# A change to a kernel

A Trainium2 kernel in raw Bass. Each change is traced through the code before it is run; then its result is given, and at the end why.

## The inputs

From the reference program:

~~~python
D_MODEL = 2048
BATCH = 1
SEQ = 256
DEPTH = 1
CHUNK = 64
N_META = 16
LEFT_PAD = CHUNK - N_META
Q_BLOCK = 128
MLA_HEADS = 16
Q_LORA = 512
KV_LORA = 512
QK_NOPE = 128
QK_ROPE = 64
V_HEAD = 128
MLA_WIDTH = MLA_HEADS * V_HEAD
MLA_SCALE = (QK_NOPE + QK_ROPE) ** -0.5
RET_HEADS = 8
RET_DK = 256
RET_DV = 256
RET_WIDTH = RET_HEADS * RET_DV
ROPE_BASE = 10000.0
IN_SIZES = (Q_LORA, KV_LORA, QK_ROPE, RET_HEADS * RET_DK, RET_HEADS * RET_DK, RET_WIDTH, RET_WIDTH, D_MODEL, D_MODEL)
IN_WIDTH = sum(IN_SIZES)
N_GROUPS = 4
EXPERTS_PER_GROUP = 8
N_EXPERTS = N_GROUPS * EXPERTS_PER_GROUP
TOP_K = 2
D_FF_EXPERT = 512
MOE_BLOCK = 128
ALPHA = (2.0 * DEPTH) ** 0.25
BETA = (8.0 * DEPTH) ** -0.25
LN_EPS = 1e-5
kernel_name = 'hybrid_mla_retention_hmoe_deepnorm'
_drawn_inputs = setup_inputs
def setup_inputs(seed: int = 0) -> dict:
    key = jax.random.key(seed)
    ks = jax.random.split(key, 24)
    f32 = jnp.float32
    def nrm(k, shape, scale):
        return jax.random.normal(k, shape, f32) * scale
    return {
        'x': nrm(ks[0], (BATCH, SEQ, D_MODEL), 1.0),
        'meta': nrm(ks[1], (N_META, D_MODEL), 1.0),
        'ln_in_g': 1.0 + nrm(ks[2], (D_MODEL,), 0.02),
        'ln_in_b': nrm(ks[3], (D_MODEL,), 0.02),
        'w_in': nrm(ks[4], (DEPTH, D_MODEL, IN_WIDTH), D_MODEL ** -0.5),
        'w_uq': nrm(ks[5], (DEPTH, Q_LORA, MLA_HEADS * (QK_NOPE + QK_ROPE)), Q_LORA ** -0.5),
        'w_ukv': nrm(ks[6], (DEPTH, KV_LORA, MLA_HEADS * (QK_NOPE + V_HEAD)), KV_LORA ** -0.5),
        'cq_g': 1.0 + nrm(ks[7], (DEPTH, Q_LORA), 0.02),
        'ckv_g': 1.0 + nrm(ks[8], (DEPTH, KV_LORA), 0.02),
        'ret_gn_g': 1.0 + nrm(ks[9], (DEPTH, RET_WIDTH), 0.02),
        'w_pa': nrm(ks[10], (DEPTH, MLA_WIDTH, D_MODEL), BETA * MLA_WIDTH ** -0.5),
        'w_pb': nrm(ks[11], (DEPTH, RET_WIDTH, D_MODEL), BETA * RET_WIDTH ** -0.5),
        'w_out': nrm(ks[12], (DEPTH, D_MODEL, D_MODEL), BETA * D_MODEL ** -0.5),
        'ln1_g': 1.0 + nrm(ks[13], (DEPTH, D_MODEL), 0.02),
        'ln1_b': nrm(ks[14], (DEPTH, D_MODEL), 0.02),
        'w_group': nrm(ks[15], (DEPTH, D_MODEL, N_GROUPS), D_MODEL ** -0.5),
        'b_group': nrm(ks[16], (DEPTH, N_GROUPS), 0.01),
        'w_expert': nrm(ks[17], (DEPTH, D_MODEL, N_EXPERTS), D_MODEL ** -0.5),
        'b_expert': nrm(ks[18], (DEPTH, N_EXPERTS), 0.01),
        'w1': nrm(ks[19], (DEPTH, N_EXPERTS, D_MODEL, D_FF_EXPERT), D_MODEL ** -0.5),
        'w3': nrm(ks[20], (DEPTH, N_EXPERTS, D_MODEL, D_FF_EXPERT), D_MODEL ** -0.5),
        'w2': nrm(ks[21], (DEPTH, N_EXPERTS, D_FF_EXPERT, D_MODEL), BETA * D_FF_EXPERT ** -0.5),
        'ln2_g': 1.0 + nrm(ks[22], (DEPTH, D_MODEL), 0.02),
        'ln2_b': nrm(ks[23], (DEPTH, D_MODEL), 0.02),
    }
def setup_inputs(seed=0):
    import zlib
    import numpy as np
    out = dict(_drawn_inputs(seed))
    spreads = {}
    factors = {'w_uq': 2.671,
     'cq_g': 8.0,
     'ckv_g': 8.0,
     'ret_gn_g': 32.166,
     'b_expert': 16.603,
     'ln2_g': 22.495,
     'ln2_b': 22.981,
     'b_group': 40.806}
    for name, (base, spread) in spreads.items():
        noise = np.random.default_rng([zlib.crc32(name.encode()), seed]).standard_normal(out[name].shape)
        drawn = base * np.exp(spread * noise) if base else spread * noise
        out[name] = __import__('jax').numpy.asarray(drawn.astype(out[name].dtype))
    for name, factor in factors.items():
        out[name] = (out[name] * factor).astype(out[name].dtype)
    return out
~~~

## The kernel

This version passes the check below. Parts that the changes do not touch are left out, as marked.

~~~python
from contextlib import ExitStack
import concourse.bass as bass
from concourse import mybir
F32 = mybir.dt.float32
F32R = mybir.dt.float32r
I32 = mybir.dt.int32
U32 = mybir.dt.uint32
ALU = mybir.AluOpType
ACT = mybir.ActivationFunctionType
AXX = mybir.AxisListType.X
P = 128
D_MODEL = 2048
KD = D_MODEL // P
N_META = 16
SEQ = 256
TT = SEQ // P
# ... lines 17 to 32 left out
N_GROUPS, PER_GROUP = 4, 8
N_EXP = N_GROUPS * PER_GROUP
FF = 512
KF = FF // P
SLOTS = 64
# ... lines 38 to 42 left out
HELD = 4
# ... lines 44 to 46 left out
N_KV = N_KR + 1
N_Q = N_KV + MLA_PAIRS
# ... lines 49 to 54 left out
def need(eng, sem, value):
    if not isinstance(value, int) or value > 0:
        eng.wait_ge(sem, value)
class Chain:
    def __init__(self, eng, sem):
        self.eng, self.sem, self.count, self.shift = eng, sem, 0, 0
# ... lines 61 to 69 left out
def moe_trunk(nc, ins, out):
    ctx = ExitStack()
    base = (nc.sbuf_base + 63) // 64 * 64
    end = nc.sbuf_usable_end
    def place(name, shape, at, dtype=F32):
        size = 4
        for s in shape[1:]:
            size *= s
        assert base + at + size <= end, (name, base + at + size, end)
        return nc.alloc_sbuf_tensor_at(name, shape, dtype, offset=base + at)
    def sem(name):
        return ctx.enter_context(nc.semaphore(name))
    with ctx:
# ... lines 83 to 135 left out
        K0 = 204800
# ... lines 137 to 163 left out
        ps = ctx.enter_context(nc.psum_tensor("ps", [P, 8, 512], F32))
# ... lines 165 to 235 left out
        def rows(w, u, c0, width=512):
            return w[512 * u:512 * (u + 1), bass.ds(c0, width)].rearrange("(k p) n -> p k n", p=P)
        def unit_view(t, slot, width=512):
            return t[:, slot, 0:4 * width].rearrange("p (k n) -> p k n", k=4)
        CONSTS = [(lng[:, :], ins["ln_in_g"]), (lnb[:, :], ins["ln_in_b"]), (ones[:, :], ins["ones"])]
        LATE = [(cg[:, 0, :], ins["cq_g"]), (cg[:, 1, :], ins["ckv_g"]), (rot[:, :], ins["rot"]),
# ... lines 242 to 248 stand in the diff
        OUTSIDE = 4 * SCRATCH_ROWS
        RING_AT = (32768, 49152, 0, 16384, 114688, 163840)
        raw2 = [place(f"raw2_{i}", [P, 2, U], at) for i, at in enumerate(RING_AT)]
        wl2 = [place(f"wl2_{i}", [P, 2, U], at, F32R) for i, at in enumerate(RING_AT)]
        wh2 = place("wh2", [P, HELD, U], 65536, F32R)
        xs = place("xs", [P, TT, KD, P], 98304)
        xg = place("xg", [P, 2, KD, 2, 2 * SLOTS], 131072, F32R)
        yt = place("yt", [P, KD, SEQ], 115712)
        hx = place("hx", [P, KF, 2 * SLOTS], 180224, F32R)
# ... lines 258 to 260 left out
        wr = place("wr", [P, KD, N_GROUPS + N_EXP], 199680)
        g1t = place("g1t", [P, KD], 201984)
        b1t = place("b1t", [P, KD], 202048)
        lgt = place("lgt", [N_GROUPS + N_EXP, SEQ], 199680)
        gwr = place("gwr", [P, KD, N_GROUPS + N_EXP], 202112)
        wsum = place("wsum", [P, 2, N_GROUPS + N_EXP], 204416)
        wsumb = place("wsumb", [P, 2, N_GROUPS + N_EXP], K0 + 3968)
        lraw = place("lraw", [P, TT, N_GROUPS + N_EXP], K0 + 4256)
# ... lines 269 to 273 left out
        ln2g = place("ln2g", [P, D_MODEL], RING_AT[2])
        ln2b = place("ln2b", [P, D_MODEL], RING_AT[2] + 8192)
        M0 = 183296
        ab = place("ab", [P, 2, FF], M0)
# ... lines 278 to 285 stand in the diff
        wt = place("wt", [P, TT, N_EXP], M0 + 10048)
        asg = place("asg", [P, TT, N_EXP], M0 + 10304)
        lg = place("lg", [P, TT, N_GROUPS + N_EXP], M0 + 10560)
        r1 = place("r1", [P, TT, N_EXP], M0 + 10848)
        r2 = place("r2", [P, TT, N_EXP], M0 + 11104)
        oh1 = place("oh1", [P, TT, N_EXP], M0 + 11360)
        rs = place("rs", [P, 24], M0 + 11616)
        oh2 = place("oh2", [P, TT, N_EXP], K0 + 4736)
        ohg = place("ohg", [P, TT, N_GROUPS], K0 + 4992)
        eg = place("eg", [P, TT, N_GROUPS], K0 + 5056)
        ex = place("ex", [P, TT, 2], K0 + 5120)
        gmask = place("gmask", [P, TT, N_GROUPS], K0 + 4608)
        hx2 = place("hx2", [P, KF, 2 * SLOTS], M0 + 10048, F32R)
        slots2 = place("slots2", [P, 2 * SLOTS], K0 + 2560)
        before = place("before", [P, P], K0 + 3072)
        fold = place("fold", [P, SLOTS], K0 + 3584)
        order = place("order", [P, N_EXP], K0 + 3840)
        brt = place("brt", [P, N_GROUPS + N_EXP], K0 + 7616)
# ... lines 304 to 321 left out
        s_lgt = sem("s_lgt")
        s_lgc = sem("s_lgc")
# ... lines 324 to 328 left out
        s_mxr = sem("s_mxr")
# ... lines 330 to 335 left out
        s_ac = sem("s_ac")
        s_bc = sem("s_bc")
# ... lines 338 to 344 stand in the diff
        s_hxl = sem("s_hxl")
        s_pg = sem("s_pg")
        s_gt = sem("s_gt")
        s_xg = sem("s_xg")
        s_xgl = sem("s_xgl")
# ... lines 350 to 357 left out
        s_stc = sem("s_stc")
# ... lines 359 to 369 left out
        s_mean = sem("s_mean")
        s_sq2 = sem("s_sq2")
# ... lines 372 to 384 stand in the diff
            return raw2[x % RING2 // 2][:, x % 2, :]
        def wl_of(turn, x):
# ... lines 387 to 391 left out
        def body(first):
            return [*range(4), *range(4, 20)] if first else [*range(-4, 20)]
# ... lines 394 to 402 stand in the diff
        def sync_experts(sp):
            def load(turn, x, to, src):
# ... lines 405 to 411 left out
                elif n < 10:
                    sp.wait_ge(s_lgt, 1)
                else:
                    sp.wait_ge(s_xs, TT)
                sp.dma_start(to, src).then_inc(s_raw2[x % RING2 // LOAD2], 16)
            def up(turn, x, w, e):
                v = w[bass.ds(e, 1), :, :].rearrange("a (p k) n -> p (a k) n", p=P)
                for u in (0, 2):
                    to = raw2[(x + u) % RING2 // 2]
                    load(turn, x + u, to[:, :, :].rearrange("p s (k n) -> p (s k) n", k=4), v[:, 4 * u:4 * u + 8, :])
            def down(turn, x, e):
                v = w2[bass.ds(e, 1), :, :].rearrange("a (p c) n -> p (a c) n", p=P)
                for c in (0, 2):
                    load(turn, x + c, raw2[(x + c) % RING2 // 2][:, :, :], v[:, c:c + 2, :])
            def pair(turn, p, first=False, last=False):
# ... lines 427 to 431 left out
                if last:
# ... lines 433 to 437 left out
            def one_round(turn, rounds):
# ... lines 439 to 443 left out
                sp.wait_ge(s_all, rounds)
# ... lines 445 to 459 left out
            sp.dma_start(ln2g[:, :], ins["ln2_g"].broadcast_to([P, D_MODEL])).then_inc(s_ln2, 16)
            sp.dma_start(ln2b[:, :], ins["ln2_b"].broadcast_to([P, D_MODEL])).then_inc(s_ln2b, 16)
# ... lines 462 to 467 left out
        def stage_constants(pool):
            pool.wait_ge(s_m, 9)
            for dst, src in ((ln1g[:, :], ins["ln1_g"].broadcast_to([P, D_MODEL])),
# ... lines 471 to 475 left out
                             (slots2[:, :], ins["slots"]), (before[:, :], ins["before"]),
# ... lines 477 to 483 left out
        def pool_experts(pool):
            def scatter(filled, par):
                pool.wait_ge(s_h1, TT)
                pool.wait_ge(s_ye[par], filled)
                pool.indirect_dma_start(yscr[:, :], bass.IndirectOffsetOnAxis(dest[0:SLOTS, par:par + 1], 0),
# ... lines 489 to 495 left out
            def rows_there(rounds):
                for par in range(2):
                    pool.wait_ge(s_scat[par], 16 * PAIRS * rounds - 16)
                if not isinstance(rounds, int):
                    pool.wait_ge(s_used2, 24 * PAIRS * rounds - 4)
# ... lines 501 to 508 left out
                    rows_there(r + 2)
        def scalar_experts(act):
            def hi(turn, x):
                if whole(turn, x):
                    return
                landed2(act, turn, x)
                if isinstance(turn, int) and 24 * turn + x <= HELD:
                    act.wait_ge(s_wused, N_UNITS)
                else:
                    done(act, turn, x - HELD)
                nc.scalar.activation(wh2[:, x % HELD, :], raw_of(turn, x), ACT.Copy).then_inc(s_wh2, 1)
            def gathered(g, par, q, bank=None):
                act.wait_ge(s_gt, GQ * g + q + 1)
                nc.scalar.activation(xg[:, par, 4 * q:4 * q + 4, :, 0:SLOTS],
                                     ps[:, bank or 7 - q % 2, :].rearrange("p (k a s) -> p k a s", k=4, a=2),
                                     ACT.Copy).then_inc(s_xg, 1)
            def copy_up(turn, x, j, v):
                done(act, turn, x)
                need(act, s_hm, j)
                nc.scalar.activation(ab[:, v, :].rearrange("q (c p) -> q c p", c=KF),
                                     ps[:, v, :].rearrange("q (p c) -> q c p", c=KF),
# ... lines 530 to 536 stand in the diff
                r = own_rows(par)
                nc.scalar.activation(yall[r, :].rearrange("p (b c) -> p b c", b=4), ps[r, 2:6, :],
                                     ACT.Copy, scale=wsc[r, par:par + 1]).then_inc(s_yc, 1)
            def last_outputs(turn):
                for c in range(2):
                    b = LAST_BANK[2 * c]
                    if c == 0:
                        done(act, turn, 23)
                        need(act, s_scat[1], 16 * turn)
                    h = slice(D_MODEL // 2 * c, D_MODEL // 2 * (c + 1))
                    r = own_rows(1)
                    nc.scalar.activation(yall[r, h].rearrange("p (b c) -> p b c", b=2), ps[r, b:b + 2, :],
                                         ACT.Copy, scale=wsc[r, 1:2]).then_inc((s_yh, s_yc)[c], 1)
            def pair(turn, par, first=False, early=None, last=False, rounds=None):
                for x in body(first):
                    k = step(x, first)
                    if k == 11:
                        copy_up(turn, x, 2 * turn, 1)
                    if k == (19 if last else 23):
                        copy_up(turn, x, 2 * turn + 1, 1)
                    if x + HELD != HELD or not early:
# ... lines 558 to 563 stand in the diff
                        sigmoid(2 * turn - 1)
                    if k == 3:
# ... lines 566 to 568 left out
                    if k == 12 and not early:
                        sigmoid(2 * turn)
                    if k == 15:
                        copy_up(turn, x, 2 * turn + 1, 0)
                    if k == (23 if last else 19):
# ... lines 574 to 579 stand in the diff
                    if k in (1, 10) and last:
                        nc.scalar.activation(xn[:, k % 2, :].rearrange("q (p k) -> q k p", k=KD),
                                             xs[:, k % 2, :, :], ACT.Copy).then_inc(s_own, 1)
                    for q in range(GQ):
                        if k == (G_FIRST if first else G_AT)[q] and not last:
                            gathered(turn + 1, 1 - par, q)
            def one_round(turn, rounds, early=None):
                if not early:
                    for q in range(GQ):
                        gathered(turn, 0, q)
                    for x in range(HELD):
                        hi(turn, x)
                pair(turn, 0, first=True, early=early)
# ... lines 593 to 597 left out
                pair(turn + PAIRS - 1, 1, last=True, rounds=rounds)
                last_outputs(turn + PAIRS - 1)
            def weights_exp():
                for n in range(2):
# ... lines 602 to 608 stand in the diff
                                     ACT.Copy).then_inc(s_xs, 1)
            hi(0, 3)
            for q in range(GQ):
                if q == 2:
                    hi(0, 4)
                gathered(0, 0, q, FIRST_BANK[q])
            one_round(0, 1, early=weights_exp)
            act.wait_ge(s_nx, 1)
            more = act.value_load(nxi[0:1, 0:1], min_val=0, max_val=ROUNDS - 1)
            with act.If(more > 0):
# ... lines 619 to 625 left out
        def vector_experts(dve, own):
# ... lines 627 to 641 left out
            def gathered_rest(g, par, q, bank=None):
                dve.wait_ge(s_xg, GQ * g + q + 1)
                k = slice(4 * q, 4 * q + 4)
                nc.vector.tensor_tensor(xg[:, par, k, :, SLOTS:2 * SLOTS],
                                        ps[:, bank or 7 - q % 2, :].rearrange("p (k a s) -> p k a s", k=4, a=2),
                                        xg[:, par, k, :, 0:SLOTS].bitcast(F32), ALU.subtract).then_inc(s_xgl, 1)
            def lo(turn, x):
                if whole(turn, x):
                    return
                dve.wait_ge(s_wh2, split_units(turn, x) + 1)
                nc.vector.tensor_tensor(wl_of(turn, x), raw_of(turn, x), wh2[:, x % HELD, :].bitcast(F32),
                                        ALU.subtract).then_inc(s_wl2, 1)
            for t in range(TT):
                stream(t)
            def b3(v, n):
                return v.unsqueeze(2).broadcast_to([P, TT, n])
            def first_max(values, n, oh, tmp, top):
                own.after(nc.vector.tensor_reduce(top, values, AXX, ALU.max))
                own.after(nc.vector.tensor_tensor(tmp, values, b3(top, n), ALU.is_ge))
                own.after(nc.vector.scalar_tensor_tensor(tmp, tmp, -64.0, order[:, 0:n].unsqueeze(1).broadcast_to([P, TT, n]),
                                                         ALU.mult, ALU.add))
                own.after(nc.vector.tensor_reduce(top, tmp, AXX, ALU.min))
                own.after(nc.vector.tensor_tensor(oh, tmp, b3(top, n), ALU.is_equal))
            G, E = N_GROUPS, N_EXP
# ... lines 666 to 677 left out
            own.after(nc.vector.tensor_tensor(r1[:, :, 0:G], gl, brt[:, 0:G].unsqueeze(1).broadcast_to([P, TT, G]), ALU.add))
            first_max(r1[:, :, 0:G], G, ohg[:, :, :], r2[:, :, 0:G], rs[:, 0:2])
            own.after(nc.vector.tensor_scalar(gmask[:, :, :], ohg[:, :, :], -1.0, 1e30, ALU.add, ALU.mult))
            own.after(nc.vector.tensor_tensor(r1[:, :, :], el, brt[:, G:G + E].unsqueeze(1).broadcast_to([P, TT, E]), ALU.add))
            r14 = r1[:, :, :].rearrange("p t (g e) -> p t g e", g=G)
            own.after(nc.vector.tensor_tensor(r14, r14, gmask[:, :, :].unsqueeze(3).broadcast_to([P, TT, G, PER_GROUP]), ALU.add))
            first_max(r1[:, :, :], E, oh1[:, :, :], r2[:, :, :], rs[:, 8:10])
            own.after(nc.vector.scalar_tensor_tensor(r1[:, :, :], oh1[:, :, :], -4e30, r1[:, :, :], ALU.mult, ALU.add))
            first_max(r1[:, :, :], E, oh2[:, :, :], r2[:, :, :], rs[:, 8:10])
# ... lines 687 to 689 left out
            own.after(nc.vector.tensor_scalar(r1[:, :, :], asg[:, :, :], -1000.0, 1000.0, ALU.mult, ALU.add))
            dve.wait_ge(s_rank, 1)
# ... lines 692 to 712 stand in the diff
                dve.wait_ge(s_mxr, 1)
                for k, oh in enumerate((oh1, oh2)):
                    own.after(nc.vector.tensor_tensor(r2[:, :, :], oh[:, :, :], el, ALU.mult))
                    own.after(nc.vector.tensor_reduce(rs[:, 10 + 2 * k:12 + 2 * k], r2[:, :, :], AXX, ALU.add))
                own.after(nc.vector.tensor_tensor(rs[:, 14:16], rs[:, 10:12], rs[:, 12:14], ALU.max))
                nc.vector.tensor_tensor(ex[:, :, 0], rs[:, 10:12], rs[:, 14:16], ALU.subtract)
                nc.vector.tensor_tensor(ex[:, :, 1], rs[:, 12:14], rs[:, 14:16], ALU.subtract).then_inc(s_r1, 1)
            def combine_weights():
                dve.wait_ge(s_mxt, 1)
                own.after(nc.vector.tensor_reduce(nxf[:, 0:1], ps[0:1, 5, 0:P], AXX, ALU.max))
                own.after(nc.vector.tensor_scalar(nxf[:, 1:2], nxf[:, 0:1], float(SLOTS), None, ALU.is_gt))
                own.after(nc.vector.scalar_tensor_tensor(nxf[:, 2:3], nxf[:, 0:1], float(2 * SLOTS), nxf[:, 1:2], ALU.is_gt, ALU.add))
                own.after(nc.vector.scalar_tensor_tensor(nxf[:, 3:4], nxf[:, 0:1], float(3 * SLOTS), nxf[:, 2:3], ALU.is_gt, ALU.add))
                nc.vector.tensor_copy(nxi[:, 0:1], nxf[:, 3:4]).then_inc(s_nx, 1)
                dve.wait_ge(s_r2, 2)
                own.after(nc.vector.tensor_reduce(rs[:, 4:6], eg[:, :, :], AXX, ALU.add))
                own.after(nc.vector.tensor_tensor(r2[:, :, 0:G], eg[:, :, :], ohg[:, :, :], ALU.mult))
                own.after(nc.vector.tensor_reduce(rs[:, 6:8], r2[:, :, 0:G], AXX, ALU.add))
                own.after(nc.vector.reciprocal(rs[:, 4:6], rs[:, 4:6]))
                own.after(nc.vector.tensor_tensor(rs[:, 6:8], rs[:, 6:8], rs[:, 4:6], ALU.mult))
                own.after(nc.vector.tensor_tensor(rs[:, 16:18], ex[:, :, 0], ex[:, :, 1], ALU.add))
                own.after(nc.vector.reciprocal(rs[:, 16:18], rs[:, 16:18]))
                own.after(nc.vector.tensor_tensor(rs[:, 16:18], rs[:, 16:18], rs[:, 6:8], ALU.mult))
                own.after(nc.vector.tensor_tensor(ex[:, :, :], ex[:, :, :], b3(rs[:, 16:18], 2), ALU.mult))
                own.after(nc.vector.tensor_tensor(wt[:, :, :], oh1[:, :, :], ex[:, :, 0:1].broadcast_to([P, TT, E]), ALU.mult))
                own.after(nc.vector.tensor_tensor(r2[:, :, :], oh2[:, :, :], ex[:, :, 1:2].broadcast_to([P, TT, E]), ALU.mult))
                own.after(nc.vector.tensor_tensor(wd[:, :, :, 0], wt[:, :, :], r2[:, :, :], ALU.add))
                dve.wait_ge(s_tok, 1)
                own.after(nc.vector.scalar_tensor_tensor(wd[:, :, :, 1], oh2[:, :, :], float(SEQ),
                                                         tokm[:, :].unsqueeze(2).broadcast_to([P, TT, E]),
                                                         ALU.mult, ALU.add))
# ... lines 744 to 770 stand in the diff
            def choices(t, rounds):
                for r in range(2):
                    dve.wait_ge(s_y[2 * t + r], 16 * rounds)
                nc.vector.tensor_tensor(acc[:, t, :], acc[:, t, :], yrow[:, t, 1, :], ALU.add).then_inc(s_yy, 1)
            def last_rest(turn, rounds):
                for c in range(2):
                    dve.wait_ge((s_yh, s_yc)[c], (rounds, 2 * turn + 2)[c])
# ... lines 778 to 788 left out
            def pair(turn, p, par, first=False, early=None, last=False):
                for x in body(first):
                    k = step(x, first)
# ... lines 792 to 822 stand in the diff
                        lo(turn, x)
                pair(turn, 0, 0, first=True, early=early)
                if early:
# ... lines 826 to 830 left out
                pair(turn + PAIRS - 1, PAIRS - 1, 1, last=True)
                choices(0, rounds)
                last_rest(turn + PAIRS - 1, rounds)
                choices(1, rounds)
                return more if early else None
            more = one_round(0, 1, early=(exponents, combine_weights))
            with dve.If(more > 0):
                with dve.Fori(0, more) as r:
                    nc.vector.tensor_scalar_add(rk_[:, :, :], rk_[:, :, :], -float(SLOTS)).then_inc(s_next, 1)
# ... lines 840 to 883 left out
        def tensor_experts(pe, turn_stream, logits):
            for j in range(4):
                turn_stream(j)
            def keep_warm(count, bank=4):
                for _ in range(count):
                    nc.tensor.matmul(ps[:, bank, 0:P], ones[:, :], ident[:, :], start=True, stop=True, skip_group_check=True)
# ... lines 890 to 892 left out
            pe.wait_ge(s_lgc, 1)
            for t in range(TT):
                m = nc.tensor.transpose(ps[:, 1, (N_GROUPS + N_EXP) * t:(N_GROUPS + N_EXP) * (t + 1)],
                                        lgt[:, P * t:P * (t + 1)], ident[0:N_GROUPS + N_EXP, 0:N_GROUPS + N_EXP])
# ... lines 897 to 900 left out
                keep_warm(1)
            pe.wait_ge(s_asg, 1)
# ... lines 903 to 918 stand in the diff
                raw = whole(turn, x)
                if raw:
# ... lines 921 to 924 left out
                for i, (o, s, c) in enumerate(pairs_):
# ... lines 926 to 929 left out
                    else:
                        nc.tensor.matmul(o, s, wh2[:, x % HELD, c:c + 512], start=st, stop=False, skip_group_check=True)
# ... lines 932 to 934 left out
            def up(turn, x, u, v, par, a):
                o = ps[:, v, :]
# ... lines 937 to 943 stand in the diff
                for s, v in waits:
                    need(pe, s, v)
                for v in range(2):
                    for f in range(KF):
                        c = SLOTS * (4 * v + f)
# ... lines 949 to 955 stand in the diff
                for x in body(first):
                    k = step(x, first)
                    j = 2 * turn
                    if early and k < 4:
                        pe.wait_ge(s_xgl, k + 1)
                    elif k == 0:
                        pe.wait_ge(s_xgl, GQ * turn + GQ)
                    if k == 0:
                        need(pe, s_ac, j)
                    if early and k == 8:
                        pe.wait_ge(s_mxr, 1)
                        nc.tensor.transpose(ps[0:1, 5, 0:P], rs[:, 18:19], ident[:, :]).then_inc(s_mxt, 1)
                    if k == 16 and early:
# ... lines 969 to 972 left out
                    if k == 8:
                        need(pe, s_bc, j)
                    if k == 12:
                        pe.wait_ge(s_ac, j + 1)
                    if k == (20 if last else 16):
                        pe.wait_ge(s_hxl, j + 1)
                        need(pe, s_ye[1], turn)
                    if k == (16 if last else 20):
# ... lines 981 to 984 left out
                    elif k < 8 or (20 <= k if last else 16 <= k < 20):
# ... lines 986 to 988 left out
                    elif k < 16:
                        up(turn, x, u, 0, par, 1)
# ... lines 991 to 1014 stand in the diff
                                     start=True, stop=False, skip_group_check=True)
            def last_pair_back(t):
                for c in range(4):
                    nc.tensor.matmul(ps[:, FINAL_BANK[t][c], :], selt[:, P * t:P * (t + 1)], yall[:, 512 * c:512 * (c + 1)],
                                     start=False, stop=True, skip_group_check=True).then_inc(s_cmb, 1)
# ... lines 1020 to 1026 stand in the diff
                    pair(turn + 2 * i, 0)
                    pair(turn + 2 * i + 1, 1)
                pair(turn + PAIRS - 2, 0)
                pair(turn + PAIRS - 1, 1, last=True, rounds=rounds)
                last = turn + PAIRS - 1
                pe.wait_ge(s_hxl, 2 * last + 2)
                pe.wait_ge(s_hp, 2 * last + 2)
                for c in range(KF):
                    down(last, 20 + c, c, LAST_BANK, hx2)
                pe.wait_ge(s_ye[0], last + 1)
                pe.wait_ge(s_own, 2 * rounds)
                stream_back(0)
                pe.wait_ge(s_ye[1], last + 1)
                last_pair_back(0)
                stream_back(1)
                last_pair_back(1)
            keep_warm(4, 0)
# ... lines 1044 to 1050 stand in the diff
                with pe.Fori(0, more) as r:
                    pe.wait_ge(s_yy, TT * (r + 1))
                    one_round(PAIRS * (r + 1), r + 2)
# ... lines 1054 to 1060 left out
        def _(sp):
            def load(n, turn, dst, src):
                need(sp, s_wused, n - RING1 + 1 + 4 * turn if n >= RING1 or not isinstance(turn, int) or turn else 0)
# ... lines 1064 to 1078 left out
            need(sp, s_wused, N_KR - RING1 + 1)
# ... lines 1080 to 1085 left out
            for g in range(MLA_PAIRS):
# ... lines 1087 to 1091 left out
                for to, at, width in ((0, 0, head), (head + ROPE, head, NOPE), (head, head + NOPE, ROPE)):
                    sp.dma_start(dst[:, :, to:to + width], src[:, :, at:at + width]).then_inc(s_raw[n % RING1], 16)
# ... lines 1094 to 1103 left out
            with sp.Fori(1, 4 + 1) as i:
# ... lines 1105 to 1107 left out
                sp.dma_start(yscr[bass.ds(P * i - P, P), :].rearrange("p (b c) -> p b c", c=4 * SLOTS),
                             zeros[:, :].unsqueeze(1).broadcast_to([P, KD // 2, 4 * SLOTS])).then_inc(s_zs, 16)
            sp.wait_ge(s_wused, N_GB + 28)
            sp.wait_ge(s_gst, 16)
            for j in range(4):
                c = slice(512 * j, 512 * (j + 1))
                sp.dma_start(xr[:, :, c], ins["x"][0, :, c].rearrange("(t p) n -> p t n", p=P)).then_inc(s_rx[j], 16)
                for v in range(2):
                    sp.dma_start(gr[:, v, c], gscr[v:v + 1, c].broadcast_to([P, 512])).then_inc(s_rx[j], 16)
# ... lines 1117 to 1119 left out
        def _(act):
            def hi(n, turn=0):
                landed = 16 * (n // RING1 + 1 + turn + more_loads(n))
                act.wait_ge(s_raw[n % RING1], landed)
                need(act, s_wused, n - RING1 + 1 + 4 * turn if n >= RING1 else 0)
                c = 4 * unit_width(n)
                nc.scalar.activation(wh[:, n % RING1, 0:c], raw1[:, n % RING1, 0:c], ACT.Copy).then_inc(s_wh, 1)
# ... lines 1127 to 1131 left out
            def latents(j, last):
                act.wait_ge(s_wused, last + 1)
# ... lines 1134 to 1141 left out
            def latent_hi(j, count):
                act.wait_ge(s_cn, KR * count)
                c = LAT_C0[j]
                nc.scalar.activation((cqh, ckh)[j][:, :, c:LT], csq[:, j, :, c:LT], ACT.Copy).then_inc(s_ch, 1)
            def key_copy(g):
                act.wait_ge(s_wused, N_KV + g + 1)
                b = 4 * (g % 2)
                nc.scalar.activation(kn[:, 2 * g:2 * g + 2, :], ps[:, b:b + 2, 0:LT], ACT.Copy).then_inc(s_kc, 1)
            def query_copy(g):
                act.wait_ge(s_wused, N_Q + g + 1)
                b = 2 * (g % 4)
                nc.scalar.activation(qro[:, 2 * g + 1, :], ps[:, b + 1, 0:SEQ], ACT.Copy).then_inc(s_qc, 1)
                nc.scalar.activation(qn[:, 2 * g:2 * g + 2, :], ps[:, b, :].rearrange("p (a q) -> p a q", a=2),
                                     ACT.Copy).then_inc(s_qc, 1)
# ... lines 1156 to 1163 left out
            def transposed(h):
# ... lines 1165 to 1167 left out
                nc.scalar.activation(ptm[0:2 * N_META, h % 2, :], ps[0:2 * N_META, 6 + h % 2, SEQ:2 * SEQ],
                                     ACT.Copy).then_inc(s_ptc, 1)
            def sigmoid_a(c):
                act.wait_ge(s_wused, N_GA + 4 * (c + 1))
                b = 2 * (c % 2)
                nc.scalar.activation(mrg[:, :, 512 * c:512 * (c + 1)], ps[:, b:b + 2, :], ACT.Sigmoid).then_inc(s_g, 1)
# ... lines 1174 to 1180 left out
            nc.scalar.activation(grow[:, :], ps[0:2 * KD, 7, 0:P], ACT.Copy).then_inc(s_gc0, 1)
            for c in range(2):
# ... lines 1183 to 1185 left out
                nc.scalar.activation(wh[:, 0, U // 2 * c:U // 2 * (c + 1)], raw1[:, 0, U // 2 * c:U // 2 * (c + 1)],
                                     ACT.Copy).then_inc((s_wh0, s_wh)[c], 1)
# ... lines 1188 to 1196 left out
            for n in range(N_GA):
# ... lines 1198 to 1203 left out
                if n == N_KV:
                    act.wait_ge(s_wused, N_KR + 1)
                    nc.scalar.activation(krt[:, :], ps[:, 4, 0:LT], ACT.Copy).then_inc(s_krc, 1)
# ... lines 1207 to 1233 left out
            def values(g, x):
                act.wait_ge(s_task, 10 * g + x + 1)
                if x < 2:
                    nc.scalar.activation(vn[:, x, :], ps[:, 6 + x, :], ACT.Copy).then_inc(s_vn, 1)
                else:
                    nc.scalar.activation(vnm[0:N_META, :], ps[0:N_META, 6, :], ACT.Copy).then_inc(s_vn, 1)
            def ret_gate(g):
                act.wait_ge(s_wused, N_RET + 16 * (g + 1))
                nc.scalar.activation(sil[:, :, :], ps[:, 0:2, :], ACT.Sigmoid).then_inc(s_sig, 1)
            def retention(turn, first=False):
                for k in range(16):
                    hi(N_RET + k + 2, 4 * turn)
                    if k == 12:
                        act.wait_ge(s_wused, N_RET + 12 + 16 * turn)
                        act.wait_ge(s_rqr, turn + 1)
                        nc.scalar.activation(vt[:, :, :], ps[:, 2:6, 0:LT], ACT.Copy).then_inc(s_vt, 1)
# ... lines 1250 to 1253 left out
            def gates(turn, first=False):
                for k in range(8):
# ... lines 1256 to 1258 left out
                    hi(N_GB + k + 2, 2 * turn)
                    if k == 4:
                        act.wait_ge(s_wused, N_GB + 4 + 8 * turn)
                        act.wait_ge(s_m, 4 + turn + 1)
                        nc.scalar.activation(gate[:, :, :], ps[:, 4:6, :], ACT.Sigmoid).then_inc(s_g, 1)
# ... lines 1264 to 1269 left out
            for b in range(KD):
                act.wait_ge(s_mt, b + 1)
                nc.scalar.activation(oth[:, b, :], ps[:, b % 8, 0:SEQ], ACT.Copy).then_inc(s_mth, 1)
            def turned(j):
                act.wait_ge(s_yt, j + 1)
                act.wait_ge(s_rd, 4)
                nc.scalar.activation(yt[:, 4 * j:4 * j + 4, :],
                                     ps[:, 2 * j:2 * j + 2, :].rearrange("p b (k q) -> p (b k) q", k=2),
                                     ACT.Copy).then_inc(s_ytc, 1)
            for k in range(14):
# ... lines 1280 to 1287 stand in the diff
            own = Chain(dve, s_dve)
            def lo(n, turn=0):
                dve.wait_ge(s_wh, n + 1 + 4 * turn)
                c = 4 * unit_width(n)
                nc.vector.tensor_tensor(wl[:, n % RING1, 0:c], raw1[:, n % RING1, 0:c],
                                        wh[:, n % RING1, 0:c].bitcast(F32), ALU.subtract).then_inc(s_wl, 1)
# ... lines 1294 to 1479 left out
            def scores(g, x):
# ... lines 1481 to 1487 left out
                else:
                    nc.vector.tensor_tensor(stm[0:N_META, :, :], ps[0:N_META, 7, :].rearrange("p (a q) -> p a q", a=2),
                                            decay_m[:, bass.ds(2 * g, 2), :], ALU.mult).then_inc(s_std, 1)
# ... lines 1491 to 1643 left out
        def _(pe):
# ... lines 1645 to 1738 left out
            def values(g):
                n, bank = N_KV + g, 4 * (g % 2) + 2
# ... lines 1741 to 1759 left out
            def queries(g):
                n, bank = N_Q + g, 2 * (g % 4)
# ... lines 1762 to 1869 left out
            def ret_values(g, x):
                r, c0, bank = ((P, X0, 6), (P, X1, 7), (N_META, 0, 6))[x]
# ... lines 1872 to 1969 left out
            def logits(j):
# ... lines 1971 to 1974 left out
                if j == 3:
                    m.then_inc(s_lgt, 1)
            for j in range(4):
                bank = 2 * j
# ... lines 1979 to 1999 left out
def tables(np):
# ... lines 2001 to 2033 left out
    out["slots"] = np.tile(np.concatenate([slot, slot])[None], (P, 1))
# ... lines 2035 to 2057 left out
~~~

## The check

Each version is built for the chip and then run in the instruction-level simulator with its race detector on. The run must end, and the outputs must be finite and agree with the reference within bounds. A version can fail by a data race, a semaphore race, a deadlock, NaN or inf, wrong values, a read of memory that it has not written, or a refusal by the build. The simulator fills memory that was never written with NaN and refuses most reads of bytes that still belong to an earlier tile.

## Change 1, to the kernel above

~~~diff
--- before.py
+++ after.py
@@ -242,7 +242,7 @@
                 (cos_a[:, :], ins["cos_a"]), (sin_a[:, :], ins["sin_a"]), (cos_b[:, :], ins["cos_b"]),
                 (sin_b[:, :], ins["sin_b"]), (gng[:, :], ins["ret_gn_g"])]
         N_CONST, N_LATE = len(CONSTS), len(LATE)
-        XR = (1, 7, 13, 19)
+        XR = (10, 22)
         X_SPLIT = [sum(y not in XR for y in range(x)) for x in range(25)]
         PAIRS = N_EXP // 2
         SCRATCH_ROWS = 2 * SEQ
@@ -278,8 +278,7 @@
         sg = place("sg", [P, 4 * SLOTS], M0 + 4096)
         hv = place("hv", [P, KF, SLOTS], M0 + 5120)
         zeros = place("zeros", [P, 4 * SLOTS], 182272)
-        pg = place("pg", [P, TT, 2 * SLOTS], M0 + 5120 + 1024)
-        pd = place("pd", [P, TT, 2, 2 * SLOTS], M0 + 7168)
+        pg = place("pg", [P, 2, TT, 2 * SLOTS], M0 + 5120 + 1024)
         wdc = place("wdc", [P, TT, 2, 2], M0 + 9216)
         wd = place("wd", [P, TT, N_EXP, 2], M0 + 9248)
         rk_ = place("rk_", [P, TT, N_EXP + 2], M0 + 9760)
@@ -338,7 +337,6 @@
         s_pd = sem("s_pd")
         s_hm = sem("s_hm")
         s_sg = sem("s_sg")
-        s_ha = sem("s_ha")
         s_hb = sem("s_hb")
         s_hp = sem("s_hp")
         s_hxh = sem("s_hxh")
@@ -372,13 +370,13 @@
         s_res = sem("s_res")
         w1, w3, w2 = ins["w1"][0], ins["w3"][0], ins["w2"][0]
         def split_units(turn, x):
-            return (24 - len(XR)) * (turn + x // 24) + X_SPLIT[x % 24] - 1
+            return (24 - len(XR)) * (turn + x // 24) + X_SPLIT[x % 24]
         def own_rows(par):
             return slice(SLOTS * par, SLOTS * (par + 1))
         def other_rows(par):
             return slice(SLOTS * (1 - par), SLOTS * (2 - par))
         def whole(turn, x):
-            return x % 24 in XR or (isinstance(turn, int) and 24 * turn + x == 0)
+            return x % 24 in XR
         def unit_no(turn, x):
             return 24 * turn + x if isinstance(turn, int) else None
         def raw_of(turn, x):
@@ -394,9 +392,9 @@
         def step(x, first):
             return x if first and x < 4 else x + 4
         GQ = 4
-        G_AT = (4, 8, 16, 20)
+        G_AT = (4, 8, 15, 17)
         FIRST_BANK = (7, 6, 5, 4)
-        G_FIRST = (8, 10, 16, 20)
+        G_FIRST = (8, 10, 16, 18)
         LAST_BANK = (0, 1, 6, 7)
         FINAL_BANK = ((2, 3, 4, 5), LAST_BANK)
         routed = []
@@ -530,7 +528,10 @@
                                      ACT.Copy).then_inc((s_ac, s_bc)[v], 1)
             def sigmoid(j):
                 act.wait_ge(s_hm, j + 1)
-                nc.scalar.activation(sg[:, :], ps[:, 6, 0:4 * SLOTS], ACT.Sigmoid).then_inc(s_sg, 1)
+                nc.scalar.activation(sg[:, :], ps[:, 6, 0:4 * SLOTS], ACT.Silu).then_inc(s_sg, 1)
+            def hidden_hi(j, to=hx):
+                act.wait_ge(s_hp, j + 1)
+                nc.scalar.activation(to[:, :, 0:SLOTS], hv[:, :, :], ACT.Copy).then_inc(s_hxh, 1)
             def outputs(turn, x, j, par, before_):
                 done(act, turn, x)
                 need(act, s_scat[par], 16 * before_)
@@ -558,6 +559,11 @@
                         hi(turn, x + HELD)
                     if k == 14 and early:
                         sigmoid(2 * turn)
+                        hidden_hi(2 * turn)
+                    if k == 1 and not first:
+                        hidden_hi(2 * turn - 1)
+                    if k == 13 and not early:
+                        hidden_hi(2 * turn)
                     if k == 9 and early:
                         early()
                     if k == 0 and not first:
@@ -574,6 +580,7 @@
                         outputs(turn, x, 2 * turn, 0, turn)
                     if k == 20 and last:
                         sigmoid(2 * turn + 1)
+                        hidden_hi(2 * turn + 1, hx2)
                     if k == 10 and last:
                         act.wait_ge(s_st, rounds)
                         nc.scalar.activation(selt[:, :], ps[:, 7, 0:SEQ], ACT.Copy, scale=1.0 / ALPHA).then_inc(s_stc, 1)
@@ -602,7 +609,10 @@
                     act.wait_ge(s_r1, n + 1)
                     dst = eg if n == 0 else ex
                     nc.scalar.activation(dst[:, :, :], dst[:, :, :], ACT.Exp).then_inc(s_r2, 1)
-            hi(0, 2)
+            for x in range(3):
+                hi(0, x)
+            act.wait_ge(s_lgt, 1)
+            nc.scalar.activation(lgt[:, :], ps[0:N_GROUPS + N_EXP, 0, 0:SEQ], ACT.Copy).then_inc(s_lgc, 1)
             for t in range(TT):
                 act.wait_ge(s_h1, t + 1)
                 nc.scalar.activation(xs[:, t, :, :], mrg[:, t, :].rearrange("q (p k) -> q k p", k=KD),
@@ -692,21 +702,18 @@
             pr = ps[:, 6:8, 0:E]
             own.after(nc.vector.tensor_tensor(rk_[:, :, 0:E], pr, r1[:, :, :], ALU.add))
             own.after(nc.vector.tensor_scalar_add(rk_[:, :, E:E + 2], rk_[:, :, 0:2], -float(SLOTS)))
-            def gather_matrix(g, col):
-                need(dve, s_gt, GQ * g)
+            def gather_matrix(g, col, par):
+                need(dve, s_hm, 2 * (g - 1) if not isinstance(g, int) or g else 0)
                 slots = slots2[:, :].rearrange("p (a s) -> p a s", a=2).unsqueeze(1).broadcast_to([P, TT, 2, SLOTS])
                 ranks = rk_[:, :, bass.ds(col, 2)].unsqueeze(3).broadcast_to([P, TT, 2, SLOTS])
-                nc.vector.tensor_tensor(pg[:, :, :].rearrange("p t (a s) -> p t a s", a=2), slots, ranks,
+                nc.vector.tensor_tensor(pg[:, par, :, :].rearrange("p t (a s) -> p t a s", a=2), slots, ranks,
                                         ALU.is_equal).then_inc(s_pg, 1)
-            gather_matrix(0, 0)
+            gather_matrix(0, 0, 0)
             own.after(nc.vector.scalar_tensor_tensor(r2[:, :, :], rk_[:, :, 0:E], 1.0, asg[:, :, :], ALU.add, ALU.mult))
-            for q in range(2):
+            nc.vector.tensor_reduce(rs[:, 18:19], r2[:, :, :].rearrange("p t e -> p (t e)"), AXX, ALU.max).then_inc(s_mxr, 1)
+            for q in range(GQ):
+                lo(0, q)
                 gathered_rest(0, 0, q, FIRST_BANK[q])
-            nc.vector.tensor_reduce(rs[:, 18:19], r2[:, :, :].rearrange("p t e -> p (t e)"), AXX, ALU.max).then_inc(s_mxr, 1)
-            lo(0, 2)
-            for q in range(2, GQ):
-                gathered_rest(0, 0, q, FIRST_BANK[q])
-            lo(0, 3)
             def exponents():
                 own.after(nc.vector.tensor_reduce(rs[:, 2:4], gl, AXX, ALU.max))
                 nc.vector.tensor_tensor(eg[:, :, :], gl, b3(rs[:, 2:4], G), ALU.subtract).then_inc(s_r1, 1)
@@ -744,27 +751,16 @@
                 own.after(nc.vector.memset(beyond[:, :], float(OUTSIDE)))
             def select(turn, p):
                 need(dve, s_hm, 2 * turn)
-                slots = slots2[:, :].unsqueeze(1).unsqueeze(1).broadcast_to([P, TT, 2, 2 * SLOTS])
-                ranks = rk_[:, :, bass.ds(2 * p, 2)].unsqueeze(3).broadcast_to([P, TT, 2, 2 * SLOTS])
-                nc.vector.tensor_tensor(pd[:, :, :, :], slots, ranks, ALU.is_equal)
                 nc.vector.tensor_copy(wdc[:, :, :, :], wd[:, :, bass.ds(2 * p, 2), :]).then_inc(s_pd, 1)
-            def hidden(j, par, before_):
-                product(j, par, before_)
-                hidden_split(j)
             def product(j, par, before_):
                 dve.wait_ge(s_sg, j + 1)
-                a = ps[:, 6, 0:4 * SLOTS].rearrange("p (f s) -> p f s", f=KF)
                 b = ps[:, 6, 4 * SLOTS:8 * SLOTS].rearrange("p (f s) -> p f s", f=KF)
-                nc.vector.tensor_tensor(hv[:, :, :], a, sg[:, :].rearrange("p (f s) -> p f s", f=KF),
-                                        ALU.mult).then_inc(s_ha, 1)
                 need(dve, s_scat[par], 16 * before_)
                 nc.vector.tensor_copy(wsc[:, par:par + 1], ps[:, 7, 0:1])
                 nc.vector.tensor_tensor(dest[:, par:par + 1], ps[:, 7, 1:2], beyond[:, :], ALU.add)
-                dve.wait_ge(s_ha, j + 1)
-                nc.vector.tensor_tensor(hv[:, :, :], hv[:, :, :], b, ALU.mult).then_inc(s_hp, 1)
+                nc.vector.tensor_tensor(hv[:, :, :], b, sg[:, :].rearrange("p (f s) -> p f s", f=KF),
+                                        ALU.mult).then_inc(s_hp, 1)
             def hidden_split(j, to=hx):
-                dve.wait_ge(s_hp, j + 1)
-                nc.vector.tensor_scalar_mul(to[:, :, 0:SLOTS], hv[:, :, :], 1.0).then_inc(s_hxh, 1)
                 dve.wait_ge(s_hxh, j + 1)
                 nc.vector.tensor_tensor(to[:, :, SLOTS:2 * SLOTS], hv[:, :, :], to[:, :, 0:SLOTS].bitcast(F32),
                                         ALU.subtract).then_inc(s_hxl, 1)
@@ -792,31 +788,36 @@
                     if k == (11 if first else 5):
                         select(turn, p)
                     if k == 2 and first:
-                        gather_matrix(turn + 1, 2 * p + 2)
+                        gather_matrix(turn + 1, 2 * p + 2, 1 - par)
                     if k == 20 and last:
                         product(2 * turn + 1, 1, turn)
                         hidden_split(2 * turn + 1, hx2)
                     if k == 13 and early:
-                        hidden(2 * turn, 0, turn)
+                        product(2 * turn, 0, turn)
+                        hidden_split(2 * turn)
                     lo(turn, x + HELD)
                     if k in (3, 10) and early:
                         early[k == 10]()
                     if k == 0 and not first:
-                        hidden(2 * turn - 1, 1, turn - 1)
+                        product(2 * turn - 1, 1, turn - 1)
+                    if k == 1 and not first:
+                        hidden_split(2 * turn - 1)
+                    if k == 13 and not early:
+                        hidden_split(2 * turn)
                     if k == 1 and not first and not last:
-                        gather_matrix(turn + 1, 2 * p + 2)
+                        gather_matrix(turn + 1, 2 * p + 2, 1 - par)
                     for q in range(GQ):
                         if k == (G_FIRST if first else G_AT)[q] and not last:
                             gathered_rest(turn + 1, 1 - par, q)
                     if k == 7 and not first:
                         output_rest(2 * turn - 1, 1)
                     if k == 12 and not early:
-                        hidden(2 * turn, 0, turn)
+                        product(2 * turn, 0, turn)
                     if k == (23 if last else 19):
                         output_rest(2 * turn, 0)
             def one_round(turn, rounds, early=None):
                 if not early:
-                    gather_matrix(turn, 0)
+                    gather_matrix(turn, 0, 0)
                     for q in range(GQ):
                         gathered_rest(turn, 0, q)
                     for x in range(HELD):
@@ -903,16 +904,16 @@
             nc.tensor.matmul(ps[:, 6, 0:N_EXP], before[:, :], asg[:, 0, :], start=True, stop=True)
             nc.tensor.matmul(ps[:, 7, 0:N_EXP], ones[:, :], asg[:, 0, :], start=True, stop=False)
             nc.tensor.matmul(ps[:, 7, 0:N_EXP], before[:, :], asg[:, 1, :], start=False, stop=True).then_inc(s_rank, 1)
-            def gather(g, q, *waits):
+            def gather(g, q, par, *waits):
                 pe.wait_ge(s_pg, g + 1)
                 for s, v in waits:
                     need(pe, s, v)
                 need(pe, s_xgl, GQ * g + max(q - 1, 0))
-                gather_blocks(q, 7 - q % 2)
-            def gather_blocks(q, bank):
+                gather_blocks(q, 7 - q % 2, par)
+            def gather_blocks(q, bank, par):
                 for b in range(4):
                     for t in range(TT):
-                        m = nc.tensor.matmul(ps[:, bank, P * b:P * (b + 1)], xs[:, t, 4 * q + b, :], pg[:, t, :],
+                        m = nc.tensor.matmul(ps[:, bank, P * b:P * (b + 1)], xs[:, t, 4 * q + b, :], pg[:, par, t, :],
                                              start=t == 0, stop=t == 1, skip_group_check=True)
                 m.then_inc(s_gt, 1)
             def unit(turn, x, pairs_, start, stop):
@@ -937,7 +938,7 @@
                 unit(turn, x, [(o, xg[:, par, 4 * u + k, a, :], 512 * k) for k in range(4)], u == 0, u == 3)
             def down(turn, x, c, banks=(2, 3, 4, 5), of=hx):
                 unit(turn, x, [(ps[:, banks[nb], :], of[:, c, :], 512 * nb) for nb in range(4)], c == 0, c == 3)
-            def mix(turn, j, a, *waits):
+            def mix(turn, j, a, par, *waits):
                 pe.wait_ge(s_ac, j + 1)
                 pe.wait_ge(s_bc, j + 1)
                 pe.wait_ge(s_pd, turn + 1)
@@ -949,7 +950,7 @@
                         nc.tensor.matmul(ps[:, 6, c:c + SLOTS], ab[:, v, P * f:P * (f + 1)], fold[:, :],
                                          start=True, stop=True, skip_group_check=True)
                 for t in range(TT):
-                    m = nc.tensor.matmul(ps[:, 7, 0:2], pd[:, t, a, :], wdc[:, t, a, :], start=t == 0, stop=t == 1,
+                    m = nc.tensor.matmul(ps[:, 7, 0:2], pg[:, par, t, SLOTS * a:SLOTS * (a + 1)].unsqueeze(1).broadcast_to([P, 2, SLOTS]), wdc[:, t, a, :], start=t == 0, stop=t == 1,
                                          skip_group_check=True)
                 m.then_inc(s_hm, 1)
             def pair(turn, par, first=False, early=False, last=False, rounds=None):
@@ -991,24 +992,24 @@
                     else:
                         up(turn, x, u, 1, par, 1)
                     if early and k < 2:
-                        gather_blocks(2 + k, FIRST_BANK[2 + k])
+                        gather_blocks(2 + k, FIRST_BANK[2 + k], 0)
                     if k == 0 and not first:
-                        mix(turn - 1, j - 1, 1)
+                        mix(turn - 1, j - 1, 1, 1 - par)
                     if k == (14 if early else 12):
-                        mix(turn, j, 0, *([(s_hp, j), (s_stc, rounds)] if last else [(s_xgl, GQ * (turn + 1) + 2)]))
+                        mix(turn, j, 0, par, *([(s_hp, j), (s_stc, rounds)] if last else [(s_xgl, GQ * (turn + 1) + 2)]))
                     if k == 20 and last:
-                        mix(turn, j + 1, 1, (s_hp, j + 1))
+                        mix(turn, j + 1, 1, par, (s_hp, j + 1))
                     if k == 8 and last:
                         pe.wait_ge(s_pd, turn + 1)
                         pe.wait_ge(s_hp, j)
                         for t in range(TT):
                             m = nc.tensor.transpose(ps[:, 7, P * t:P * (t + 1)],
-                                                    pd[:, t, :, :].rearrange("p a s -> p (a s)")[:, SLOTS:3 * SLOTS],
+                                                    pg[:, par, t, :],
                                                     ident[:, :])
                         m.then_inc(s_st, 1)
                     for q in range(GQ):
                         if k == (G_FIRST if first else G_AT)[q] and not last:
-                            gather(turn + 1, q, (s_hp, j if q < 2 else j + 1))
+                            gather(turn + 1, q, 1 - par, (s_hp, j if q < 2 else j + 1))
             def stream_back(t):
                 for c in range(4):
                     nc.tensor.matmul(ps[:, FINAL_BANK[t][c], :], ident[:, :], xn[:, t, 512 * c:512 * (c + 1)],
@@ -1020,7 +1021,7 @@
             def one_round(turn, rounds, early=False):
                 if not early:
                     for q in range(GQ):
-                        gather(turn, q)
+                        gather(turn, q, 0)
                 pair(turn, 0, first=True, early=early)
                 pair(turn + 1, 1)
                 with pe.Fori(1, PAIRS // 2 - 1) as i:
@@ -1044,7 +1045,7 @@
             pe.wait_ge(s_pg, 1)
             pe.wait_ge(s_xs, TT)
             for q in range(2):
-                gather_blocks(q, FIRST_BANK[q])
+                gather_blocks(q, FIRST_BANK[q], 0)
             one_round(0, 1, early=True)
             more = pe.value_load(nxi[0:1, 0:1], min_val=0, max_val=ROUNDS - 1)
             with pe.If(more > 0):
@@ -1280,8 +1281,6 @@
                 hi(N_OUT + k + 2)
             for j in range(4):
                 turned(j)
-            act.wait_ge(s_lgt, 1)
-            nc.scalar.activation(lgt[:, :], ps[0:N_GROUPS + N_EXP, 0, 0:SEQ], ACT.Copy).then_inc(s_lgc, 1)
             scalar_experts(act)
         @block.vector
         def _(dve):
~~~

### Trace

1. Hunks in order.
- `XR` goes from `(1, 7, 13, 19)` to `(10, 22)`, so `X_SPLIT` changes; `G_AT` and `G_FIRST` move.
- `pd` is removed and `pg` becomes `[P, 2, TT, 2 * SLOTS]`.
- `s_ha` is removed.
- `split_units` loses its `- 1`, and `whole` loses its unit 0 case.
- ScalarE: `sigmoid` uses `Silu`; new `hidden_hi` writes `hx`/`hx2` and increments `s_hxh`; the prologue runs `hi(0, 0..2)`, then the `lgt` copy moved from the earlier block.
- VectorE: `gather_matrix` takes `par` and waits on `s_hm`; the prologue interleaves `lo(0, q)` with `gathered_rest`; `select` fills only `wdc`; `product` is one multiply; `hidden_split` keeps only the subtraction.
- TensorE: `gather`, `gather_blocks`, `mix` and the transpose read `pg[:, par]`.

2. Size of `pg`: 2·2·128·4 = 2048 bytes, from M0+6144 to M0+8192. `wdc` starts at M0+9216 and `hv` ends at M0+5120+4·64·4 = M0+6144. Neither overlaps `pg`, and the old `pd` range covers the growth.

3. Counts. `X_SPLIT[0]` = 0, so `lo(0, 0)` waits `s_wh2` ≥ 1, `lo(0, 3)` waits 4. Units 10 and 22 are skipped, giving 22 per turn, matching `24 - len(XR)`. Removing `- 1` matches unit 0 now being split. The numbering closes.

4. Is `pg` overwritten while still read? `gather_matrix(turn + 1, ..., 1 - par)` waits `s_hm` ≥ 2·turn, which includes `mix(turn - 1, ..., 1, ...)`, the last reader of that half. For turn 1, g = 2 needs `s_hm` ≥ 2, both mixes of turn 0. For a later round's g = 16, it needs 30, so turn 14 (half 0) is finished; the final transpose of turn 15 reads half 1. TensorE matmuls complete in program order, as the Trainium skill's TensorE page states, so the earlier gathers are finished too. Closed.

5. Does the merged matrix hold what `mix` needs? The old `pd[:, t, a, :]` was the rank of column 2p+a compared with the slot list twice. The new operand broadcasts `pg[:, par, t, SLOTS*a:SLOTS*(a+1)]` as `[P, 2, SLOTS]`, the same 128 columns. The old transpose slice `SLOTS:3 * SLOTS` was the second half for a = 0 and the first for a = 1, equal to `pg[:, par, t, :]`. Values agree.

6. Hidden product. Before: a·sigmoid(a)·b. Now `Silu` on a, then times b in `product`. Same value; `b` is the only PSUM operand. `hidden_hi` waits `s_hp` ≥ j+1, and `hidden_split` waits `s_hxh` ≥ j+1 before reading `to`. `hv` is next written by `product(j+1)`, later on VectorE than `hidden_split(j)`, which waited for the ScalarE read. `sg` is rewritten only after ScalarE itself passed `hidden_hi(j)`'s `s_hp` wait.

7. Is there a cycle? At k = 12 in a middle turn TensorE mixes, ScalarE runs `sigmoid`, VectorE `product`; at k = 13 ScalarE issues `hi` then `hidden_hi`, VectorE issues `lo` then `hidden_split`. TensorE needs `s_hxl` only at k = 16. Gathers q = 2, 3 at 15 and 17 wait `s_hp` ≥ j+1, already produced at 12. `mix` at the next k = 0 follows `s_xgl` ≥ GQ·turn+GQ, so banks 6 and 7 are drained. No cycle appears.

8. Reuse of `hx`. `down` for 2·turn−1 runs at k 4 to 7 and `hidden_hi(2·turn)` follows the mix at 12 through `s_hm`, `s_sg` and `s_hp`, after those in-order matmuls. Closed.

9. Moved `lgt` copy: it still waits `s_lgt` ≥ 1, raised by `logits(3)`. The preceding `hi(0, 0..2)` wait for loads and `s_wused` ≥ N_UNITS; the load gates of the first four units are partly left out, so their exact timing is not settled here.

10. Now the `wh2` ring, `HELD` = 4 slots. Slot of unit x is `x % HELD`. Unit 0 used to be whole and never occupied slot 0; now `hi(0, 0)` writes `wh2[:, 0, :]`. The next writer of slot 0 is `hi(0, 4)`. What does it wait for? In `hi`: `if isinstance(turn, int) and 24 * turn + x <= HELD: act.wait_ge(s_wused, N_UNITS)`. With turn 0, x = 4, 4 <= 4 is true, so `done(act, turn, x - HELD)` is not called. It waits only for its own load and the old weight stream.

11. Where is it issued? In the unchanged prologue: `hi(0, 3)`, then `for q in range(GQ): if q == 2: hi(0, 4)`. Before it are `gathered(0, 0, 0, ...)` and `gathered(0, 0, 1, ...)`, waiting `s_gt` ≥ 1 and ≥ 2.

12. Do those waits imply unit 0 is consumed? `s_gt` 1 and 2 come from `gather_blocks(q, FIRST_BANK[q], 0)` for q in 0, 1, before `one_round`. TensorE's unit 0 comes later, inside `pair` at k = 0 after `pe.wait_ge(s_xgl, k + 1)`, and reads `wh2[:, x % HELD, c:c + 512]`. `s_gt` = 3 is raised after unit 0, but it is awaited by `gathered(0, 0, 2)`, after `hi(0, 4)`. The load of unit 4 is in a separate ring entry (twelve units in `RING_AT`), and its gate is `s_wused` ≥ N_UNITS; neither orders it after unit 0.

13. VectorE too: `lo(0, 0)` reads `wh2[:, 0, :]` after `gather_matrix` raised `s_pg`. ScalarE's path to `hi(0, 4)` depends on `s_pg` ≥ 1 but not on `lo(0, 0)`: `gathered` waits only on `s_gt`. So that read is unordered against the write as well.

14. Could the guard at `if x + HELD != HELD or not early` help? It only skips a second `hi(0, 4)` in the early pair; the early write stays. For x = 5, 5 <= 4 is false and `done(act, 0, 1)` orders the write. The hazard is confined to slot 0 of round 0.

15. Weighing: the gather selection, hidden path and counts close. The unordered write is `hi(0, 4)` on `wh2[:, 0, :]` against TensorE's unit 0 and VectorE's `lo(0, 0)`. No semaphore orders them on any schedule, so the race detector is expected to report it before any wrong values are compared. The forecast is a data race.

Verdict before the run: it fails with a data race (chance of passing: 4 in 100).

### Result

The version was refused by the build.

~~~text
AssertionError: matmul: the stationary operand (lhsT) lowers to [[512, 128], [0, 2], [1, 64]], which must be a [K, M] pattern with exactly one free dimension (got 3 dims including the partition dim); slice or rearrange lhsT so its free dims merge (the compiler back end: "RHS AP can only have one free dimension")
  line 1049, in tensor_experts: one_round(0, 1, early=True)
  line 1025, in one_round: pair(turn, 0, first=True, early=early)
  line 999, in pair: mix(turn, j, 0, par, *([(s_hp, j), (s_stc, rounds)] if last else [(s_xgl, GQ * (turn + 1) + 2)]))
  line 953, in mix: m = nc.tensor.matmul(ps[:, 7, 0:2], pg[:, par, t, SLOTS * a:SLOTS * (a + 1)].unsqueeze(1).broadcast_to([P, 2, SLOTS]), wdc[:, t, a, :], start=t == 0, stop=t == 1,
~~~

## Trying a fix

The message refuses the `mix` matmul into `ps[:, 7, 0:2]`. Its stationary operand, 64 columns of `pg` broadcast to `[P, 2, SLOTS]`, lowers to `[0, 2], [1, 64]`: step 0 cannot merge, so two free dimensions remain. The change set this off by replacing contiguous `pd`. A repair can fill both partition halves through one-dimensional operands. Storing columns A, B, A makes B|A and A|B contiguous: one 128-column product fills partitions 64 to 127 correctly, then a 64-column product overwrites 0 to 63. `pg` grows to 3072 bytes, ending at M0 + 9216, where `wdc` starts. No other printed matmul broadcasts its stationary operand. Steps 10 to 13 give a separate fault, unreached by the build: `hi(0, 4)` must wait for unit 0, so its guard becomes `< HELD`.

~~~diff
--- before.py
+++ after.py
@@ -279,5 +279,5 @@
         hv = place("hv", [P, KF, SLOTS], M0 + 5120)
         zeros = place("zeros", [P, 4 * SLOTS], 182272)
-        pg = place("pg", [P, 2, TT, 2 * SLOTS], M0 + 5120 + 1024)
+        pg = place("pg", [P, 2, TT, 3 * SLOTS], M0 + 5120 + 1024)
         wdc = place("wdc", [P, TT, 2, 2], M0 + 9216)
         wd = place("wd", [P, TT, N_EXP, 2], M0 + 9248)
@@ -511,5 +511,5 @@
                     return
                 landed2(act, turn, x)
-                if isinstance(turn, int) and 24 * turn + x <= HELD:
+                if isinstance(turn, int) and 24 * turn + x < HELD:
                     act.wait_ge(s_wused, N_UNITS)
                 else:
@@ -707,5 +707,9 @@
                 slots = slots2[:, :].rearrange("p (a s) -> p a s", a=2).unsqueeze(1).broadcast_to([P, TT, 2, SLOTS])
                 ranks = rk_[:, :, bass.ds(col, 2)].unsqueeze(3).broadcast_to([P, TT, 2, SLOTS])
-                nc.vector.tensor_tensor(pg[:, par, :, :].rearrange("p t (a s) -> p t a s", a=2), slots, ranks,
+                nc.vector.tensor_tensor(pg[:, par, :, 0:2 * SLOTS].rearrange("p t (a s) -> p t a s", a=2), slots, ranks,
+                                        ALU.is_equal)
+                nc.vector.tensor_tensor(pg[:, par, :, 2 * SLOTS:3 * SLOTS],
+                                        slots2[:, 0:SLOTS].unsqueeze(1).broadcast_to([P, TT, SLOTS]),
+                                        rk_[:, :, bass.ds(col, 1)].broadcast_to([P, TT, SLOTS]),
                                         ALU.is_equal).then_inc(s_pg, 1)
             gather_matrix(0, 0, 0)
@@ -914,5 +918,5 @@
                 for b in range(4):
                     for t in range(TT):
-                        m = nc.tensor.matmul(ps[:, bank, P * b:P * (b + 1)], xs[:, t, 4 * q + b, :], pg[:, par, t, :],
+                        m = nc.tensor.matmul(ps[:, bank, P * b:P * (b + 1)], xs[:, t, 4 * q + b, :], pg[:, par, t, 0:2 * SLOTS],
                                              start=t == 0, stop=t == 1, skip_group_check=True)
                 m.then_inc(s_gt, 1)
@@ -951,6 +955,9 @@
                                          start=True, stop=True, skip_group_check=True)
                 for t in range(TT):
-                    m = nc.tensor.matmul(ps[:, 7, 0:2], pg[:, par, t, SLOTS * a:SLOTS * (a + 1)].unsqueeze(1).broadcast_to([P, 2, SLOTS]), wdc[:, t, a, :], start=t == 0, stop=t == 1,
-                                         skip_group_check=True)
+                    nc.tensor.matmul(ps[:, 7, 0:2], pg[:, par, t, SLOTS * (1 - a):SLOTS * (3 - a)], wdc[:, t, a, :],
+                                     start=t == 0, stop=t == 1, skip_group_check=True)
+                for t in range(TT):
+                    m = nc.tensor.matmul(ps[0:SLOTS, 7, 0:2], pg[:, par, t, SLOTS * a:SLOTS * (a + 1)], wdc[:, t, a, :],
+                                         start=t == 0, stop=t == 1, skip_group_check=True)
                 m.then_inc(s_hm, 1)
             def pair(turn, par, first=False, early=False, last=False, rounds=None):
@@ -1005,5 +1012,5 @@
                         for t in range(TT):
                             m = nc.tensor.transpose(ps[:, 7, P * t:P * (t + 1)],
-                                                    pg[:, par, t, :],
+                                                    pg[:, par, t, 0:2 * SLOTS],
                                                     ident[:, :])
                         m.then_inc(s_st, 1)
~~~

Every stationary operand in `mix` is now one contiguous run, and both partition halves receive the chosen expert's weights. The second group starts only after the first is finished, so clearing bits in its quadrants loses nothing. `hi(0, 4)` waits for unit 0, which needs only `lo(0, 0)` and the first gather, so no cycle appears. Risks are left-out aliases of the earlier-written `pg` and `wh2`, and the left-out body of `done`. A pass is more likely than not. Chance of passing: 66 in 100.

The patched version passed the check.

The run confirms that the build takes the operands and the check passes; nothing was run on a chip. The patch cures the fault for the check, giving up the single compare and adding a product per `mix`. The `< HELD` guard was not tested alone and rests on the left-out `done`. "needs only `lo(0, 0)` and the first gather" is false: TensorE also issues `gather_blocks` for q = 1 before unit 0. Placing the early `hi(0, 4)` after `gathered(0, 0, 2)` is an untried alternative: that call waits for `s_gt` ≥ 3, which TensorE raises after unit 0.

## Why change 1 failed

The deciding rule comes from the message: without a DoubleRow `perf_mode`, a stationary operand is one partition dimension and exactly one free dimension, so neighbouring free dimensions must merge. A dimension of step 0 cannot merge with a run of 64. Before the change `pd` held both copies in memory, so `pd[:, t, a, :]` was 128 contiguous elements and needed no broadcast.

On a chip. The build refuses this version, so no program exists and nothing reaches a chip.

The trace in hindsight. Step 5 stopped short. Its values do agree, but it closed on "the same 128 columns" without asking whether a stationary operand may have two free dimensions that do not merge. Writing out the steps and counts shows it from the printed shape alone.

Steps 10 to 14 describe a likely race that no run reached: it belongs to the simulator, which comes after the build. Before the change unit 0 was whole, so slot 0 had no earlier user. The patched version keeps the early `hi(0, 4)` but sends it through `done`; no run shows that guard by itself to be needed. Step 15's "on any schedule" says only that no printed wait orders the pair, and its forecast of a data race was wrong for this version, which the build refused first.

Step 7 placed `mix` and `product` at 12 for a middle turn correctly, but left the early turn's 14 and 13 unexamined; the patched version keeps those. Its "TensorE needs `s_hxl` only at k = 16" is too narrow: the printed wait stands at k = 20 in the last turn, and the `down` that step 8 puts at k 4 to 7 reads the halves that `hidden_split(2 * turn - 1)` writes, for which no wait is printed; one likely stands in left-out lines.

To carry over. When a change feeds a matmul's stationary operand from a broadcast or a reshaped slice, write its steps and counts and check that the free dimensions merge into one before comparing values.
